# A change to a kernel

A Trainium2 kernel in Tile. Each change is traced through the code before it is run; then its result is given, and at the end why.

## The inputs

From the reference program:

~~~python
D_MODEL = 1024
BATCH = 1
SEQ = 1024
DEPTH = 2
CHUNK = 64
SB_HEADS = 8
SB_HEAD_DIM = D_MODEL // 16
SB_WIDTH = SB_HEADS * SB_HEAD_DIM
SB_BLOCK = 128
HG_HEAD_DIM = D_MODEL // 8
HG_HEADS = 4
HG_WIDTH = HG_HEADS * HG_HEAD_DIM
HG_CHUNK = CHUNK // 4
MIX_WIDTH = SB_WIDTH + HG_WIDTH
IN_WIDTH = 3 * SB_WIDTH + 4 * HG_WIDTH
SPLIT_POINTS = (SB_WIDTH, 2 * SB_WIDTH, 3 * SB_WIDTH,
                3 * SB_WIDTH + HG_WIDTH, 3 * SB_WIDTH + 2 * HG_WIDTH,
                3 * SB_WIDTH + 3 * HG_WIDTH)
CONV_WIDTH = 31
D_FF = 4 * D_MODEL
N_AB = (DEPTH + 1) // 2
N_CONV = DEPTH // 2
RMS_EPS = 1e-6
LN_EPS = 1e-5
kernel_name = "hybrid_stickbreak_hgrn2_conformer_trunk"
_first_inputs = setup_inputs
_narrow_inputs = setup_inputs
~~~

The reference program's inputs, by name, type and shape:

~~~text
x: float32 [1, 1024, 1024]
norm_mix_g: float32 [2, 1024]
norm_ffn_g: float32 [2, 1024]
w_in_ab: float32 [1, 1024, 3584]
w_out_ab: float32 [1, 1024, 1024]
hg_lb_logits: float32 [3, 512]
hg_norm_g: float32 [1, 4, 128]
conv_w_glu: float32 [1, 1024, 2048]
conv_b_glu: float32 [1, 2048]
conv_w_dw: float32 [1, 31, 1024]
conv_b_dw: float32 [1, 1024]
conv_ln_g: float32 [1, 1024]
conv_ln_b: float32 [1, 1024]
conv_w_pw: float32 [1, 1024, 1024]
conv_b_pw: float32 [1, 1024]
w_ff1: float32 [2, 1024, 4096]
w_ff2: float32 [2, 4096, 1024]
final_norm_g: float32 [1024]
~~~

## The kernel

This version passes the check below. Lines that stand in the diff are not repeated here, as marked.

~~~python
from contextlib import ExitStack
import concourse.bass as bass
import concourse.tile as tile
from concourse import mybir
from concourse.masks import make_identity
from concourse._compat import with_exitstack
F32 = mybir.dt.float32
F32R = mybir.dt.float32r
BF16 = mybir.dt.bfloat16
AF = mybir.ActivationFunctionType
ALU = mybir.AluOpType
PSUM = bass.MemoryType.PSUM
P = 128
D = 1024
T = 1024
H = 512
KT = D // P
# ... lines 18 to 23 stand in the diff
V_BGLU, V_DW, V_BDW, V_LNG, V_LNB, V_BPW, V_FIN = 48, 64, 312, 320, 328, 336, 344
NV = 352
@with_exitstack
def kernel_body(
    ctx: ExitStack,
    tc: tile.TileContext,
    xT: bass.AP,
    vecs: bass.AP,
    w_in: bass.AP,
    w_out: bass.AP,
    w_glu: bass.AP,
    w_pw: bass.AP,
    w_ff1: bass.AP,
    w_ff2: bass.AP,
    out: bass.AP,
):
    nc = tc.nc
    PE, ACT, DVE, POOL = nc.tensor, nc.scalar, nc.vector, nc.gpsimd
# ... lines 42 to 48 stand in the diff
    nc.scalar.dma_start(vec, vecs)
    ident = const.tile([P, P], F32, name="ident")
    make_identity(nc, ident)
    ones = const.tile([P, P], F32, name="ones")
    DVE.memset(ones, 1.0)
    nhalf = const.tile([P, 4], F32, name="nhalf")
    POOL.memset(nhalf, -0.5)
    o_dram = [tc.dram_tile([P, T], F32, name=f"o_dram{i}") for i in range(KT)]
    def panel(src, n):
        raw = wp.tile([P, KT * P], F32, tag="wraw", name="wraw", bufs=2)
        nc.sync.dma_start(raw[:, :n], src)
        hl = wp.tile([P, 2, KT * P], F32R, tag="whl", name="whl")
        with tc.high_priority(offset=PRIO):
            ACT.activation(hl[:, 0, :n], raw[:, :n], AF.Copy)
            DVE.tensor_tensor(hl[:, 1, :n], raw[:, :n], hl[:, 0, :n].bitcast(F32), ALU.subtract)
        return hl
    def gemm(ps, hl, mov, koff=0, start=True, stop=True):
        n = len(mov)
        for k in range(n):
            c = slice((k + koff) * P, (k + koff + 1) * P)
            hi, lo = mov[k]
            PE.matmul(ps, hl[:, 0, c], hi, start=start and k == 0, stop=False)
            PE.matmul(ps, hl[:, 0, c], lo, start=False, stop=False)
            PE.matmul(ps, hl[:, 1, c], hi, start=False, stop=stop and k == n - 1)
    def stats(pool, tag, src, count, eps, dst):
        ps = pool.tile([P, H], F32, tag=tag, name="st")
        for c in range(4):
            PE.matmul(ps[:, 2 * c:2 * c + 2], src[:, c * P:(c + 1) * P], ones[:, 0:2],
                      start=True, stop=True, skip_group_check=True)
        m = tp.tile([P, 4], F32, tag="st_m", name="st_m")
        DVE.tensor_scalar(m, ps[:, 0:8:2], 1.0 / count, eps, ALU.mult, ALU.add)
        r = tp.tile([P, 4], F32, tag="st_r", name="st_r")
        POOL.tensor_tensor(r, m, nhalf, ALU.pow)
        t = tp.tile([P, 4], F32, tag="st_t", name="st_t")
        DVE.tensor_tensor(t, r, r, ALU.mult)
        DVE.tensor_tensor(t, t, m, ALU.mult)
        DVE.tensor_scalar(t, t, -0.5, 1.5, ALU.mult, ALU.add)
        DVE.tensor_tensor(r, r, t, ALU.mult)
        pb = pool.tile([P, H], F32, tag=tag, name="stb")
        for c in range(4):
            dg = tp.tile([P, P], F32, tag="st_dg", name="st_dg")
            DVE.tensor_scalar(dg, ident, r[:, c:c + 1], None, ALU.mult)
            PE.matmul(pb[:, c * P:(c + 1) * P], ones, dg, start=True, stop=True, skip_group_check=True)
        ACT.activation(dst, pb, AF.Copy)
    def colsum_sq(src, each=None):
        acc = tp.tile([P, H], F32, tag="acc", name="acc", bufs=1)
        for k in range(KT):
            x = src(k)
            if each is not None:
                each(k, x)
            if k == 0:
                ACT.activation(acc, x, AF.Square)
            else:
                sq = tp.tile([P, H], F32, tag="sq", name="sq")
# ... lines 103 to 111 stand in the diff
    def utile(name):
# ... lines 113 to 134 stand in the diff
    mx = wk.tile([P, 4], F32, name="lbmx")
    ex = wk.tile([P, 3, 4], F32, name="lbex")
    DVE.tensor_tensor(mx, lg[:, 0], lg[:, 1], ALU.max)
    DVE.tensor_tensor(mx, mx, lg[:, 2], ALU.max)
    for r in range(3):
        DVE.tensor_tensor(ex[:, r], lg[:, r], mx, ALU.subtract)
    ACT.activation(ex, ex, AF.Exp)
    DVE.tensor_tensor(mx, ex[:, 0], ex[:, 1], ALU.add)
    DVE.tensor_tensor(mx, mx, ex[:, 2], ALU.add)
    DVE.reciprocal(mx, mx)
    DVE.tensor_tensor(lb, ex[:, 0], mx, ALU.mult)
    DVE.tensor_scalar(lbc, lb, -1.0, 1.0, ALU.mult, ALU.add)
    identb = wk.tile([P, P], BF16, name="identb")
    DVE.tensor_copy(identb, ident)
    negm = wk.tile([P, P], BF16, name="negm")
    POOL.memset(negm, 0.0)
    POOL.affine_select(negm, negm, pattern=[[-1, P]], compare_op=ALU.is_gt, fill=-1e30,
                       base=0, channel_multiplier=1)
    cmask = wk.tile([P, P], F32, name="cmask")
    POOL.memset(cmask, 1.0)
    POOL.affine_select(cmask, cmask, pattern=[[1, P]], compare_op=ALU.is_ge, fill=0.0,
                       base=0, channel_multiplier=-1)
# ... lines 157 to 387 stand in the diff
            ps = pm.tile([P, H], F32, tag="mm", name="mm")
            gemm(ps, hl, u)
            d = hs(hf)(n)
            with tc.high_priority(offset=PRIO):
                if bias is None:
# ... lines 393 to 413 stand in the diff
    cv = ctx.enter_context(tc.tile_pool(name="cv", bufs=1))
    pm2 = ctx.enter_context(tc.tile_pool(name="pm2", bufs=1, space=PSUM))
    def mm():
        return pm2.tile([P, H], F32, tag="mm2", name="mm2", bufs=4)
    def rt():
        return tq.tile([P, H], F32, tag="rbc", name="rbc", bufs=2)
# ... lines 420 to 432 stand in the diff
        for f0 in range(0, FT, GF):
            hid = []
            for f in range(f0, f0 + GF):
                hl = panel(w_ff1[layer, f], D)
                ps = mm()
                gemm(ps, hl, u)
                with tc.high_priority(offset=PRIO):
                    t = tq.tile([P, H], F32, tag="relu", name="relu")
                    ACT.activation(t, ps, AF.Relu)
                    hh = hid_p.tile([P, 2, H], F32R, tag="hid", name="hid")
                    ACT.activation(hh[:, 0], t, AF.Square)
                    s = tq.tile([P, H], F32, tag="sqr", name="sqr")
                    ACT.activation(s, t, AF.Square)
                    DVE.tensor_tensor(hh[:, 1], s, hh[:, 0].bitcast(F32), ALU.subtract)
                hid.append(hh)
                yield
            for n in range(KT):
                hl = panel(w_ff2[layer, n, :, f0 * P:(f0 + GF) * P], GF * P)
                ps = mm()
                gemm(ps, hl, parts(hid))
                d = hs(hf)(n)
                with tc.high_priority(offset=PRIO):
                    DVE.tensor_tensor(d, d, ps, ALU.add)
                yield
    halo = cv.tile([P, KT, HALO], F32, name="halo")
    def glu(hf, u, c):
        hl = panel(w_glu[KT + c], D)
        pg = pm.tile([P, H], F32, tag="mm", name="pg")
        gemm(pg, hl, u)
        hl = panel(w_glu[c], D)
        pa = pm.tile([P, H], F32, tag="mm", name="pa")
        gemm(pa, hl, u)
        a = cv.tile([P, HALO + H], F32, tag="ay", name="a", bufs=9)
        tg = tq.tile([P, H], F32, tag="tg", name="tg", bufs=1)
        with tc.high_priority(offset=PRIO):
            ACT.activation(tg, pg, AF.Sigmoid, bias=vec[:, V_BGLU + KT + c:V_BGLU + KT + c + 1])
            DVE.scalar_tensor_tensor(a[:, HALO:], pa, vec[:, V_BGLU + c:V_BGLU + c + 1], tg, ALU.add, ALU.mult)
            if hf == 0:
                POOL.memset(a[:, :HALO], 0.0)
                POOL.tensor_copy(halo[:, c], a[:, H:H + HALO])
            else:
                POOL.tensor_copy(a[:, :HALO], halo[:, c])
        return a
    def conv(a, c):
        y = cv.tile([P, HALO + H], F32, tag="ay", name="y", bufs=9)
        y = y[:, :H]
        w = lambda j: vec[:, V_DW + c * NTAP + j:V_DW + c * NTAP + j + 1]
        DVE.tensor_scalar(y, a[:, 0:H], w(0), vec[:, V_BDW + c:V_BDW + c + 1], ALU.mult, ALU.add)
        for j in range(1, NTAP):
            DVE.scalar_tensor_tensor(y, a[:, j:j + H], w(j), y, ALU.mult, ALU.add)
        return y
    def ln_silu(ys):
        acc = tp.tile([P, H], F32, tag="acc", name="lacc", bufs=1)
        DVE.tensor_tensor(acc, ys[0], ys[1], ALU.add)
        for c in range(2, KT):
            DVE.tensor_tensor(acc, acc, ys[c], ALU.add)
        ps = pm2.tile([P, H], F32, tag="st", name="mean")
        PE.matmul(ps, ones, acc, start=True, stop=True)
        mu = tp.tile([P, H], F32, tag="sq", name="mu")
        ACT.activation(mu, ps, AF.Copy, scale=1.0 / D)
        for c in range(KT):
            DVE.tensor_tensor(ys[c], ys[c], mu, ALU.subtract)
        r = rt()
        stats(pm2, "st", colsum_sq(lambda c: ys[c]), D, 1e-5, r)
        res = []
        for c in range(KT):
            DVE.tensor_tensor(ys[c], ys[c], r, ALU.mult)
            DVE.tensor_scalar(ys[c], ys[c], vec[:, V_LNG + c:V_LNG + c + 1],
                              vec[:, V_LNB + c:V_LNB + c + 1], ALU.mult, ALU.add)
            sg = tp.tile([P, H], F32, tag="sq", name="sg")
            ACT.activation(sg, ys[c], AF.Sigmoid)
            DVE.tensor_tensor(sg, ys[c], sg, ALU.mult)
            res.append(utile("cu"))
            split(res[c], sg)
        return parts(res)
    def pw(cu, hf):
        project(w_pw, cu, hf, V_BPW)
    def final(hf):
        r = rt()
        src = hs(hf)
        stats(pm2, "st", colsum_sq(src), D, 1e-6, r)
        for k in range(KT):
            o = tq.tile([P, H], F32, tag="sqr", name="fo")
            DVE.scalar_tensor_tensor(o, src(k), vec[:, V_FIN + k:V_FIN + k + 1], r, ALU.mult, ALU.mult)
            nc.scalar.dma_start(out[:, k, hf * H:(hf + 1) * H], o)
    def steps(gen, n=None):
        for _ in range(n if n is not None else 1000):
            if next(gen, gen) is gen:
                break
    def glu_conv(hf, u, gen, skip):
        ys = []
        for c in range(KT):
            a = glu(hf, u, c)
            ys.append(conv(a, c))
            if c >= skip:
                steps(gen, 4)
# ... lines 529 to 535 stand in the diff
    steps(m)
    ug = norm(0, V_MIX + 8)
    m = mlp(0, 1, ub)
    steps(m, 8)
    ys = glu_conv(0, ug, m, 0)
    cu = ln_silu(ys)
    steps(m)
    ug = norm(1, V_MIX + 8)
    pw(cu, 0)
    ua = mlp_norm(1, 0)
    m = mlp(1, 0, ua)
    ys = glu_conv(1, ug, m, 3)
    cu = ln_silu(ys)
    steps(m, 24)
    pw(cu, 1)
    ub = mlp_norm(1, 1)
    steps(m)
    final(0)
    m = mlp(1, 1, ub)
    steps(m)
    final(1)
def _panels(w):
    import numpy as np
    k, n = w.shape
    return np.ascontiguousarray(w.reshape(k // P, P, n // P, P).transpose(2, 1, 0, 3).reshape(n // P, P, k))
def _cols(v):
    import numpy as np
    return np.ascontiguousarray(v.reshape(-1, P).T)
# ... lines 564 to 569 stand in the diff
        _cols(a["conv_b_glu"]), dw, _cols(a["conv_b_dw"]), _cols(a["conv_ln_g"]), _cols(a["conv_ln_b"]),
        _cols(a["conv_b_pw"]), _cols(a["final_norm_g"])], axis=1)
# ... lines 572 to 578 stand in the diff
        "w_ff1": np.stack([_panels(w) for w in a["w_ff1"]]),
        "w_ff2": np.stack([_panels(w) for w in a["w_ff2"]]),
    }
def kernel(**inputs):
    import numpy as np
    import concourse.bacc as _bacc
    import concourse.tile as _tile
    from concourse import mybir as _mybir
    from concourse.bass_utils import run_bass_kernel_spmd as _run
    nc = _bacc.Bacc("TRN2", target_bir_lowering=False, num_devices=1)
    arrays = layout(inputs)
    args = [nc.dram_tensor(k, v.shape, _mybir.dt.from_np(v.dtype), kind="ExternalInput").ap()
            for k, v in arrays.items()]
    args.append(nc.dram_tensor("outT", (P, KT, T), F32, kind="ExternalOutput").ap())
    with _tile.TileContext(nc) as tc:
        kernel_body(tc, *args)
    r = _run(nc, [arrays], core_ids=[0])
    got = r.results[0]["outT"]
    return np.ascontiguousarray(got.transpose(2, 1, 0).reshape(1, T, D))
~~~

## The check

Each version is built for the chip and then run in the instruction-level simulator with its race detector on. The run must end, and the outputs must be finite and agree with the reference within bounds. A version can fail by a data race, a semaphore race, a deadlock, NaN or inf, wrong values, a read of memory that it has not written, or a refusal by the build. The simulator fills memory that was never written with NaN and refuses most reads of bytes that still belong to an earlier tile. Tile gives a tile its slot at its first write; tiles of one tag take their slots in the order in which the code first writes them, while other ready work may be reordered; a deadlock over slots is found when the kernel is built.

## Change 1, to the kernel above

~~~diff
--- before.py
+++ after.py
@@ -18,6 +18,7 @@
 FT = 32
 NTAP = 31
 HALO = NTAP - 1
+WT = 1
 GF = 8
 PRIO = 400
 V_MIX, V_FFN, V_LB, V_HGN = 0, 16, 32, 44
@@ -42,7 +43,7 @@
     const = ctx.enter_context(tc.tile_pool(name="const", bufs=1))
     wp = ctx.enter_context(tc.tile_pool(name="wp", bufs=3))
     up = ctx.enter_context(tc.tile_pool(name="up", bufs=16))
-    hx = ctx.enter_context(tc.tile_pool(name="hx", bufs=8))
+    hx = ctx.enter_context(tc.tile_pool(name="hx", bufs=2 * KT))
     tp = ctx.enter_context(tc.tile_pool(name="tp", bufs=2))
     pm = ctx.enter_context(tc.tile_pool(name="pm", bufs=2, space=PSUM))
     vec = const.tile([P, NV], F32, name="vec")
@@ -103,9 +104,6 @@
                 ACT.activation(sq, x, AF.Square)
                 DVE.tensor_tensor(acc, acc, sq, ALU.add)
         return acc
-    def split_scaled(t, x, g):
-        ACT.activation(t[:, 0], x, AF.Copy, scale=g)
-        DVE.scalar_tensor_tensor(t[:, 1], x, g, t[:, 0].bitcast(F32), ALU.mult, ALU.subtract)
     def split(t, x):
         ACT.activation(t[:, 0], x, AF.Copy)
         DVE.tensor_tensor(t[:, 1], x, t[:, 0].bitcast(F32), ALU.subtract)
@@ -113,22 +111,27 @@
         return up.tile([P, 2, H], F32R, tag="u", name=name)
     def parts(ts):
         return [(t[:, 0], t[:, 1]) for t in ts]
-    def htile(name, dtype=F32):
-        return hx.tile([P, T], dtype, tag="hx", name=name)
+    def htile(name):
+        return hx.tile([P, H], F32, tag="hx", name=name)
+    def scaled(src, gcol, r):
+        us = []
+        for k in range(KT):
+            t = tp.tile([P, H], F32, tag="sq", name="un")
+            DVE.scalar_tensor_tensor(t, src(k), vec[:, gcol + k:gcol + k + 1], r, ALU.mult, ALU.mult)
+            us.append(utile("u"))
+            split(us[k], t)
+        return parts(us)
     s1 = ctx.enter_context(ExitStack())
     wk = s1.enter_context(tc.tile_pool(name="wk", bufs=1))
     pz = s1.enter_context(tc.tile_pool(name="pz", bufs=2, space=PSUM))
-    rmix = htile("rmix")
     u0 = []
     for hf in range(2):
-        us = [utile("u") for _ in range(KT)]
-        def load(k):
-            x = wk.tile([P, T], F32, tag="ke" if k % 5 > 2 else "be", name="xk", bufs=2 if k % 5 > 2 else 3)[:, :H]
-            (nc.scalar if k % 2 else nc.sync).dma_start(x, xT[:, k, hf * H:(hf + 1) * H])
-            return x
-        acc = colsum_sq(load, lambda k, x: split_scaled(us[k], x, vec[:, V_MIX + k:V_MIX + k + 1]))
-        stats(pz, "tr", acc, D, 1e-6, rmix[:, hf * H:(hf + 1) * H])
-        u0.append(parts(us))
+        xs = [htile("xk") for _ in range(KT)]
+        for k in range(KT):
+            (nc.scalar if k % 2 else nc.sync).dma_start(xs[k], xT[:, k, hf * H:(hf + 1) * H])
+        rm = wk.tile([P, H], F32, tag="ot", name="rm", bufs=2)
+        stats(pz, "tr", colsum_sq(lambda k: xs[k]), D, 1e-6, rm)
+        u0.append(scaled(lambda k: xs[k], V_MIX, rm))
     lg = vec[:, V_LB:V_LB + 12].rearrange("p (r h) -> p r h", r=3)
     lb = const.tile([P, 4], F32, name="lb")
     lbc = const.tile([P, 4], F32, name="lbc")
@@ -157,231 +160,220 @@
     cm = cmask.rearrange("p (b s) -> p b s", s=32)
     POOL.affine_select(cm, cm, pattern=[[-32, 4], [0, 32]], compare_op=ALU.is_ge,
                        fill=0.0, base=0, channel_multiplier=1)
-    def panels(ns, order):
-        hls = {}
-        for i, hf in order:
-            if i not in hls:
-                hls[i] = panel(w_in[ns[i]], D)
+    N_QK, N_V, N_F, N_Q, N_I, N_G = 0, 8, 12, 16, 20, 24
+    kl = wk.tile([P, T], F32R, name="kl")
+    vh = {}
+    def v_proj(pr):
+        hl = panel(w_in[N_V + pr], D)
+        for h in range(2):
+            vh[2 * pr + h] = wk.tile([P, KT, P], F32R, tag="vh", name="vh", bufs=3)
+        for hf in range(2):
             ps = pm.tile([P, H], F32, tag="mm", name="mm")
-            gemm(ps, hls[i], u0[hf])
-            yield ns[i], hf, ps, rmix[:, hf * H:(hf + 1) * H]
-    def order(n):
-        return [(i, hf) for i in range(n) for hf in range(2)]
-    def evac(dst, ps, r):
+            gemm(ps, hl, u0[hf])
+            raw = wk.tile([P, H], F32, tag="raw", name="raw", bufs=2)
+            with tc.high_priority(offset=PRIO):
+                ACT.activation(raw, ps, AF.Copy)
+            pt = pz.tile([P, 4, P], F32, tag="tr", name="vtr")
+            for c in range(4):
+                PE.transpose(pt[:, c], raw[:, c * P:(c + 1) * P], ident)
+            for h in range(2):
+                dst = vh[2 * pr + h][:, 4 * hf:4 * hf + 4]
+                hi, lo = dst[:, :, 64 * h:64 * h + 64], dst[:, :, 64 - 64 * h:128 - 64 * h]
+                src = pt[:, :, 64 * h:64 * h + 64]
+                ACT.activation(hi, src, AF.Copy)
+                DVE.tensor_tensor(lo, src, hi.bitcast(F32), ALU.subtract)
+    def qk_proj(hd):
+        qs = wk.tile([P, T], F32R, tag="qs", name="qs", bufs=2)
+        kd = wk.tile([P, T], F32R, tag="kd", name="kd", bufs=2)
+        a, b = (slice(0, 64), slice(64, 128)) if hd % 2 == 0 else (slice(64, 128), slice(0, 64))
+        hl = panel(w_in[N_QK + hd], D)
+        for hf in range(2):
+            tk = slice(hf * H, (hf + 1) * H)
+            ps = pm.tile([P, H], F32, tag="mm", name="mm")
+            gemm(ps, hl, u0[hf])
+            with tc.high_priority(offset=PRIO):
+                ACT.activation(kd[b, tk], ps[b], AF.Copy)
+                ACT.activation(qs[a, tk], ps[a], AF.Copy)
+                DVE.tensor_tensor(kl[a, tk], ps[b], kd[b, tk].bitcast(F32), ALU.subtract)
+                DVE.tensor_tensor(qs[b, tk], ps[a], qs[a, tk].bitcast(F32), ALU.subtract)
+            nc.gpsimd.dma_start(kd[a, tk], kd[b, tk])
+        return qs, kd
+    def attn(hd, hf, qs, kd):
+        rows = slice(0, 64) if hd % 2 == 0 else slice(64, 128)
+        other = slice(64, 128) if hd % 2 == 0 else slice(0, 64)
+        ot = wk.tile([P, H], F32, tag="ot", name="ot", bufs=2)
+        av = pz.tile([P, H], F32, tag="av", name="av")
+        for g in range(2):
+            ws = []
+            for i in (4 * hf + 2 * g, 4 * hf + 2 * g + 1):
+                nk = (i + 1) * P
+                be = wk.tile([P, T], F32, tag="be", name="be", bufs=3)
+                ke = wk.tile([P, T], F32, tag="ke", name="ke", bufs=2)
+                q = slice(i * P, (i + 1) * P)
+                for c0 in range(0, nk, H):
+                    w = min(H, nk - c0)
+                    z = pz.tile([P, H], F32, tag="z", name="z")
+                    PE.matmul(z[:, :w], qs[:, q], kd[:, c0:c0 + w], start=True, stop=False)
+                    if c0 + w == nk:
+                        PE.matmul(z[:, w - P:w], identb, negm, start=False, stop=False,
+                                  skip_group_check=True)
+                    PE.matmul(z[:, :w], qs[rows, q], kl[rows, c0:c0 + w], start=False, stop=True)
+                    ACT.activation(ke[:, c0:c0 + w], z[:, :w], AF.Sigmoid, scale=-0.125)
+                    ACT.activation(be[:, c0:c0 + w], z[:, :w], AF.Sigmoid, scale=0.125)
+                kr = ke[:, 0:nk][:, ::-1]
+                DVE.tensor_tensor_scan(kr, kr, kr, 1.0, ALU.mult, ALU.min)
+                DVE.tensor_tensor(be[:, 0:nk - 1], be[:, 0:nk - 1], ke[:, 1:nk], ALU.mult)
+                ws.append(be)
+            nb = 4 * hf + 2 * g + 2
+            qo = g * 256
+            for b0 in range(nb - 2, -1, -2):
+                pt = pz.tile([P, 2, 256], F32, tag="tr", name="wtr")
+                last = b0 == nb - 2
+                for b in range(2):
+                    for i in range(2):
+                        if last and b == 1 and i == 0:
+                            continue
+                        PE.transpose(pt[:, b, i * P:(i + 1) * P],
+                                     ws[i][:, (b0 + b) * P:(b0 + b + 1) * P], ident)
+                wt = wk.tile([P, 2, 2, 256], F32R, tag="wt", name="wt", bufs=WT)
+                for bs, cs in ([(slice(0, 2), slice(0, 256))] if not last else
+                               [(slice(0, 1), slice(0, 256)), (slice(1, 2), slice(P, 256))]):
+                    ACT.activation(wt[:, 0, bs, cs], pt[:, bs, cs], AF.Copy)
+                    DVE.tensor_tensor(wt[:, 1, bs, cs], pt[:, bs, cs],
+                                      wt[:, 0, bs, cs].bitcast(F32), ALU.subtract)
+                def mul(b, part, start, stop):
+                    o = P if last and b == 1 else 0
+                    PE.matmul(av[:, qo + o:qo + 256], vh[hd][:, b0 + b, :], wt[:, part, b, o:],
+                              start=start, stop=stop, skip_group_check=not (start or stop))
+                mul(0, 0, last, False)
+                mul(1, 0, False, False)
+                mul(1, 1, False, False)
+                mul(0, 1, False, b0 == 0)
+        ACT.activation(ot[rows], av[other], AF.Copy)
+        DVE.tensor_tensor(ot[rows], av[rows], ot[rows], ALU.add)
+        nc.scalar.dma_start(o_dram[hd // 2][rows, hf * H:(hf + 1) * H], ot[rows])
+    two = lambda t: t.rearrange("p (b two) -> p b two", two=2)
+    bc = lambda t, n, s: t.unsqueeze(2).broadcast_to([P, n, s])
+    states = {}
+    def hg_proj(hd, hf, what, hl, t):
+        ps = pm.tile([P, H], F32, tag="mm", name="mm")
+        gemm(ps, hl, u0[hf])
         with tc.high_priority(offset=PRIO):
-            DVE.tensor_tensor(dst, ps, r, ALU.mult)
-    def attn_proj(pr):
-        first = [(0, 0), (1, 0), (2, 0), (0, 1), (1, 1), (2, 1)]
-        qs = wk.tile([P, 2, T], F32R, tag="qs", name="qs")
-        kd = wk.tile([P, 2, T], F32R, tag="kd", name="kd")
-        kl = htile("kl", F32R)
-        vh = wk.tile([P, KT, 2, P], F32R, tag="vh", name="vh")
-        for n, hf, ps, r in panels([pr, 4 + pr, 8 + pr], order(3) if pr else first):
-            tk = slice(hf * H, (hf + 1) * H)
-            raw = wk.tile([P, H], F32, tag="raw", name="raw", bufs=2)
-            evac(raw, ps, r)
-            a, b = slice(0, 64), slice(64, 128)
-            if n < 8:
-                t = qs if n < 4 else kd
-                ACT.activation(t[a, 0, tk], raw[a], AF.Copy)
-                ACT.activation(t[b, 1, tk], raw[b], AF.Copy)
-            if n < 4:
-                DVE.tensor_tensor(qs[b, 0, tk], raw[a], qs[a, 0, tk].bitcast(F32), ALU.subtract)
-                DVE.tensor_tensor(qs[a, 1, tk], raw[b], qs[b, 1, tk].bitcast(F32), ALU.subtract)
-            elif n < 8:
-                nc.gpsimd.dma_start(kd[b, 0, tk], kd[a, 0, tk])
-                nc.gpsimd.dma_start(kd[a, 1, tk], kd[b, 1, tk])
-                DVE.tensor_tensor(kl[a, tk], raw[a], kd[a, 0, tk].bitcast(F32), ALU.subtract)
-                DVE.tensor_tensor(kl[b, tk], raw[b], kd[b, 1, tk].bitcast(F32), ALU.subtract)
+            if what == "f":
+                t["f"] = ff = htile("hf")
+                t["k"] = kk = htile("hk")
+                ACT.activation(ff, ps, AF.Sigmoid)
+                DVE.tensor_scalar(ff, ff, lbc[:, hd:hd + 1], lb[:, hd:hd + 1], ALU.mult, ALU.add)
+                DVE.tensor_scalar(kk, ff, -1.0, 1.0, ALU.mult, ALU.add)
+            elif what == "q":
+                t["q"] = htile("hq")
+                ACT.activation(t["q"], ps, AF.Copy)
+            elif what == "i":
+                raw = wk.tile([P, H], F32, tag="raw", name="raw", bufs=2)
+                ACT.activation(raw, ps, AF.Copy)
             else:
-                pt = pz.tile([P, 4, 2, 64], F32, tag="tr", name="vtr")
-                ptf = pt.rearrange("p c h d -> p c (h d)")
-                for c in range(4):
-                    PE.transpose(ptf[:, c], raw[:, c * P:(c + 1) * P], ident)
-                dst = vh[:, 4 * hf:4 * hf + 4]
-                ACT.activation(dst[:, :, :, 0:64], pt, AF.Copy)
-                DVE.tensor_tensor(dst[:, :, :, 64:128], pt, dst[:, :, :, 0:64].bitcast(F32), ALU.subtract)
-        return qs, kd, kl, vh
-    def attn(pr, hf, qs, kd, kl, vh):
-        if True:
-            ot = wk.tile([P, H], F32, tag="ot", name="ot", bufs=2)
-            for h in range(2):
-                av = pz.tile([P, H], F32, tag="av", name="av")
-                rows = slice(64 * h, 64 * h + 64)
-                for g in range(2):
-                    ws = []
-                    for i in (4 * hf + 2 * g, 4 * hf + 2 * g + 1):
-                        nk = (i + 1) * P
-                        be = wk.tile([P, T], F32, tag="be", name="be", bufs=3)
-                        ke = wk.tile([P, T], F32, tag="ke", name="ke", bufs=2)
-                        q = slice(i * P, (i + 1) * P)
-                        for c0 in range(0, nk, H):
-                            w = min(H, nk - c0)
-                            z = pz.tile([P, H], F32, tag="z", name="z")
-                            PE.matmul(z[:, :w], qs[:, h, q], kd[:, h, c0:c0 + w], start=True, stop=False)
-                            if c0 + w == nk:
-                                PE.matmul(z[:, w - P:w], identb, negm, start=False, stop=False,
-                                          skip_group_check=True)
-                            PE.matmul(z[:, :w], qs[rows, h, q], kl[rows, c0:c0 + w], start=False, stop=True)
-                            ACT.activation(ke[:, c0:c0 + w], z[:, :w], AF.Sigmoid, scale=-0.125)
-                            ACT.activation(be[:, c0:c0 + w], z[:, :w], AF.Sigmoid, scale=0.125)
-                        kr = ke[:, 0:nk][:, ::-1]
-                        DVE.tensor_tensor_scan(kr, kr, kr, 1.0, ALU.mult, ALU.min)
-                        DVE.tensor_tensor(be[:, 0:nk - 1], be[:, 0:nk - 1], ke[:, 1:nk], ALU.mult)
-                        ws.append(be)
-                    nb = 4 * hf + 2 * g + 2
-                    qo = g * 256
-                    for b0 in range(nb - 2, -1, -2):
-                        pt = pz.tile([P, 2, 256], F32, tag="tr", name="wtr")
-                        last = b0 == nb - 2
-                        for b in range(2):
-                            for i in range(2):
-                                if last and b == 1 and i == 0:
-                                    continue
-                                PE.transpose(pt[:, b, i * P:(i + 1) * P],
-                                             ws[i][:, (b0 + b) * P:(b0 + b + 1) * P], ident)
-                        wt = wk.tile([P, 2, 2, 256], F32R, tag="wt", name="wt", bufs=2)
-                        parts = [(slice(0, 2), slice(0, 256))] if not last else \
-                                [(slice(0, 1), slice(0, 256)), (slice(1, 2), slice(P, 256))]
-                        for bs, cs in parts:
-                            ACT.activation(wt[:, 0, bs, cs], pt[:, bs, cs], AF.Copy)
-                            DVE.tensor_tensor(wt[:, 1, bs, cs], pt[:, bs, cs],
-                                              wt[:, 0, bs, cs].bitcast(F32), ALU.subtract)
-                        def mul(b, part, start, stop):
-                            o = P if last and b == 1 else 0
-                            PE.matmul(av[:, qo + o:qo + 256], vh[:, b0 + b, h, :], wt[:, part, b, o:],
-                                      start=start, stop=stop, skip_group_check=not (start or stop))
-                        mul(0, 0, last, False)
-                        mul(1, 0, False, False)
-                        mul(1, 1, False, False)
-                        mul(0, 1, False, b0 == 0)
-                tmp = wk.tile([64, H], F32, tag="avt", name="avt")
-                ACT.activation(tmp, av[64:128], AF.Copy)
-                DVE.tensor_tensor(ot[rows], av[0:64], tmp, ALU.add)
-            nc.scalar.dma_start(o_dram[pr][:, hf * H:(hf + 1) * H], ot)
-    def hg_proj(hd):
-        qd = htile("hq")
-        ff = htile("hf")
-        kk = htile("hk")
+                t["g"] = htile("hg")
+                ACT.activation(t["g"], ps, AF.Sigmoid)
+                DVE.tensor_tensor(t["g"], t["g"], ps, ALU.mult)
+        if what == "i":
+            pt = pz.tile([P, 4, P], F32, tag="tr", name="itr")
+            for c in range(4):
+                PE.transpose(pt[:, c], raw[:, c * P:(c + 1) * P], ident)
+            t["i"] = htile("hi").rearrange("p (c v) -> p c v", c=4)
+            ACT.activation(t["i"], pt, AF.Copy)
+    def hg(hd, hf, t, dst):
+        ff, kk, qd, iv = t["f"], t["k"], t["q"], t["i"]
         pp = htile("hp")
-        iv = htile("hi").rearrange("p (c v) -> p c v", c=KT)
-        gt = htile("hg")
-        for n, hf, ps, r in panels([16 + hd, 12 + hd, 20 + hd, 24 + hd], order(4)):
-            tk = slice(hf * H, (hf + 1) * H)
-            if n < 16:
-                evac(qd[:, tk], ps, r)
-                continue
-            raw = wk.tile([P, H], F32, tag="raw", name="raw", bufs=2)
-            evac(raw, ps, r)
-            if n < 20:
-                ACT.activation(raw, raw, AF.Sigmoid)
-                DVE.tensor_scalar(ff[:, tk], raw, lbc[:, hd:hd + 1], lb[:, hd:hd + 1], ALU.mult, ALU.add)
-                DVE.tensor_scalar(kk[:, tk], ff[:, tk], -1.0, 1.0, ALU.mult, ALU.add)
-            elif n < 24:
-                pt = pz.tile([P, 4, P], F32, tag="tr", name="itr")
-                for c in range(4):
-                    PE.transpose(pt[:, c], raw[:, c * P:(c + 1) * P], ident)
-                ACT.activation(iv[:, 4 * hf:4 * hf + 4], pt, AF.Copy)
-            else:
-                ACT.activation(gt[:, tk], raw, AF.Sigmoid)
-                DVE.tensor_tensor(gt[:, tk], gt[:, tk], raw, ALU.mult)
-        return qd, ff, kk, pp, iv, gt
-    def hg_pre(qd, ff, kk, pp, iv, gt):
         b16 = lambda t: t.rearrange("p (b s) -> p b s", s=16)
         POOL.memset(pp, 0.0)
         DVE.tensor_copy(b16(pp)[:, :, 0], b16(ff)[:, :, 0])
         DVE.memset(b16(ff)[:, :, 0], 0.0)
         DVE.tensor_tensor_scan(pp, ff, pp, 1.0, ALU.mult, ALU.add)
-        tot = wk.tile([P, 64], F32, tag="tot16", name="tot16")
+        tot = wk.tile([P, 32], F32, tag="tot16", name="tot16")
         DVE.tensor_copy(tot, b16(pp)[:, :, 15])
         DVE.tensor_tensor(qd, qd, pp, ALU.mult)
         DVE.reciprocal(ff, pp)
-        rtot = wk.tile([P, 32], F32, tag="rtot", name="rtot")
+        rtot = wk.tile([P, 16], F32, tag="rtot", name="rtot")
         DVE.tensor_copy(rtot, b16(ff)[:, 0::2, 15])
         DVE.tensor_tensor(ff, ff, kk, ALU.mult)
-        two = lambda t: t.rearrange("p (b two) -> p b two", two=2)
         b32 = lambda t: t.rearrange("p (b two s) -> p b two s", two=2, s=16)
-        bc = lambda t, n, s: t.unsqueeze(2).broadcast_to([P, n, s])
-        DVE.tensor_tensor(b32(qd)[:, :, 0], b32(qd)[:, :, 0], bc(rtot, 32, 16), ALU.mult)
-        DVE.tensor_tensor(b32(ff)[:, :, 0], b32(ff)[:, :, 0], bc(two(tot)[:, :, 0], 32, 16), ALU.mult)
+        DVE.tensor_tensor(b32(qd)[:, :, 0], b32(qd)[:, :, 0], bc(rtot, 16, 16), ALU.mult)
+        DVE.tensor_tensor(b32(ff)[:, :, 0], b32(ff)[:, :, 0], bc(two(tot)[:, :, 0], 16, 16), ALU.mult)
         tots = [tot]
         for lv in range(3):
-            n = 32 >> lv
-            t = wk.tile([P, n], F32, tag=f"tot{n}", name="tot")
-            DVE.tensor_tensor(t, two(tots[-1])[:, :, 0], two(tots[-1])[:, :, 1], ALU.mult)
-            tots.append(t)
-        st = wk.tile([P, P], F32, tag="state", name="state")
-        return st, tots
-    def hg(hd, hf, pre, qd, ff, kk, pp, iv, gt):
-        st, tots = pre
-        tot = tots[0]
-        two = lambda t: t.rearrange("p (b two) -> p b two", two=2)
-        bc = lambda t, n, s: t.unsqueeze(2).broadcast_to([P, n, s])
-        if True:
-            tk = slice(hf * H, (hf + 1) * H)
-            sT = wk.tile([P, 4, P], F32, tag="sT", name="sT")
-            def scores(kt):
-                z = pz.tile([P, 4, P], F32, tag="z", name="zs")
-                for c in range(4):
-                    cc = slice(hf * H + c * P, hf * H + (c + 1) * P)
-                    PE.matmul(z[:, c], kt[:, cc], qd[:, cc], start=True, stop=True, skip_group_check=True)
-                return z
-            z = scores(ff)
-            DVE.tensor_tensor(sT, z, cmask.unsqueeze(1).broadcast_to([P, 4, P]), ALU.mult)
-            tv = two(tot[:, 32 * hf:32 * hf + 32])
-            w32 = lambda t: t[:, tk].rearrange("p (b s) -> p b s", s=32)
-            DVE.tensor_tensor(w32(qd), w32(qd), bc(tv[:, :, 0], 16, 32), ALU.mult)
-            DVE.tensor_tensor(w32(ff), w32(ff), bc(tv[:, :, 1], 16, 32), ALU.mult)
-            for lv in (1, 2):
-                s = 16 << lv
-                z = scores(ff)
-                for b in range(0, P, 2 * s):
-                    ACT.activation(sT[b:b + s, :, b + s:b + 2 * s], z[b:b + s, :, b + s:b + 2 * s], AF.Copy)
-                nb = H // (2 * s)
-                qv = qd[:, tk].rearrange("p (b two s) -> p b two s", two=2, s=s)
-                kv = ff[:, tk].rearrange("p (b two s) -> p b two s", two=2, s=s)
-                tv = two(tots[lv][:, hf * 2 * nb:(hf + 1) * 2 * nb])
-                DVE.tensor_tensor(qv[:, :, 1], qv[:, :, 1], bc(tv[:, :, 0], nb, s), ALU.mult)
-                DVE.tensor_tensor(kv[:, :, 0], kv[:, :, 0], bc(tv[:, :, 1], nb, s), ALU.mult)
-            pt = pz.tile([P, 4, P], F32, tag="tr", name="ktr")
+            n = 16 >> lv
+            x = wk.tile([P, n], F32, tag=f"tot{n}", name="tot")
+            DVE.tensor_tensor(x, two(tots[-1])[:, :, 0], two(tots[-1])[:, :, 1], ALU.mult)
+            tots.append(x)
+        sT = tp.tile([P, H], F32, tag="acc", name="sT", bufs=1).rearrange("p (c q) -> p c q", c=4)
+        def scores():
+            z = pz.tile([P, 4, P], F32, tag="z", name="zs")
             for c in range(4):
-                PE.transpose(pt[:, c], ff[:, hf * H + c * P:hf * H + (c + 1) * P], ident)
-            kn = wk.tile([P, 4, P], F32, tag="kn", name="kn")
-            ACT.activation(kn, pt, AF.Copy)
-            av = pz.tile([P, 4, P], F32, tag="av", name="ho")
-            for c in range(4):
-                ch = 4 * hf + c
-                cc = slice(ch * P, (ch + 1) * P)
-                PE.matmul(av[:, c], iv[:, ch], sT[:, c], start=True, stop=ch == 0)
-                if ch > 0:
-                    PE.matmul(av[:, c], st, qd[:, cc], start=False, stop=True)
-                if ch < 7:
-                    kp = pz.tile([P, P], F32, tag="tr", name="kvp")
-                    PE.matmul(kp, kn[:, c], iv[:, ch], start=True, stop=True)
-                    if ch == 0:
-                        DVE.tensor_copy(st, kp)
-                    else:
-                        DVE.scalar_tensor_tensor(st, st, tots[3][:, ch:ch + 1], kp, ALU.mult, ALU.add)
-            avf = av.rearrange("p c q -> p (c q)")
-            sq = tp.tile([P, H], F32, tag="sq", name="hsq")
-            ACT.activation(sq, avf, AF.Square)
-            rh = wk.tile([P, H], F32, tag="hrh", name="hrh")
-            stats(pz, "tr", sq, P, 1e-6, rh)
-            ot = wk.tile([P, H], F32, tag="ot", name="hot", bufs=2)
-            DVE.scalar_tensor_tensor(ot, avf, vec[:, V_HGN + hd:V_HGN + hd + 1], rh, ALU.mult, ALU.mult)
-            DVE.tensor_tensor(ot, ot, gt[:, tk], ALU.mult)
-            nc.scalar.dma_start(o_dram[4 + hd][:, tk], ot)
-    ht = []
+                cc = slice(c * P, (c + 1) * P)
+                PE.matmul(z[:, c], ff[:, cc], qd[:, cc], start=True, stop=True, skip_group_check=True)
+            return z
+        z = scores()
+        DVE.tensor_tensor(sT, z, cmask.unsqueeze(1).broadcast_to([P, 4, P]), ALU.mult)
+        w32 = lambda t: t.rearrange("p (b s) -> p b s", s=32)
+        DVE.tensor_tensor(w32(qd), w32(qd), bc(two(tot)[:, :, 0], 16, 32), ALU.mult)
+        DVE.tensor_tensor(w32(ff), w32(ff), bc(two(tot)[:, :, 1], 16, 32), ALU.mult)
+        for lv in (1, 2):
+            s = 16 << lv
+            z = scores()
+            for b in range(0, P, 2 * s):
+                ACT.activation(sT[b:b + s, :, b + s:b + 2 * s], z[b:b + s, :, b + s:b + 2 * s], AF.Copy)
+            nb = H // (2 * s)
+            qv = qd.rearrange("p (b two s) -> p b two s", two=2, s=s)
+            kv = ff.rearrange("p (b two s) -> p b two s", two=2, s=s)
+            tv = two(tots[lv])
+            DVE.tensor_tensor(qv[:, :, 1], qv[:, :, 1], bc(tv[:, :, 0], nb, s), ALU.mult)
+            DVE.tensor_tensor(kv[:, :, 0], kv[:, :, 0], bc(tv[:, :, 1], nb, s), ALU.mult)
+        pt = pz.tile([P, 4, P], F32, tag="tr", name="ktr")
+        for c in range(4):
+            PE.transpose(pt[:, c], ff[:, c * P:(c + 1) * P], ident)
+        kn = wk.tile([P, H], F32, tag="raw", name="kn", bufs=2).rearrange("p (c d) -> p c d", c=4)
+        ACT.activation(kn, pt, AF.Copy)
+        n = 4 if hf == 0 else 3
+        kv = pz.tile([P, 4, P], F32, tag="tr", name="kv")
+        for c in range(n):
+            PE.matmul(kv[:, c], kn[:, c], iv[:, c], start=True, stop=True, skip_group_check=True)
+        before = [states[hd]] if hf else [None]
+        st = wk.tile([P, 4, P], F32, tag="state", name="state", bufs=2)
+        for c in range(n):
+            if before[-1] is None:
+                DVE.tensor_copy(st[:, c], kv[:, c])
+            else:
+                DVE.scalar_tensor_tensor(st[:, c], before[-1], tots[3][:, c:c + 1], kv[:, c], ALU.mult, ALU.add)
+            before.append(st[:, c])
+        states[hd] = st[:, 3]
+        av = pz.tile([P, 4, P], F32, tag="av", name="ho")
+        for c in range(4):
+            PE.matmul(av[:, c], iv[:, c], sT[:, c], start=True, stop=before[c] is None)
+            if before[c] is not None:
+                PE.matmul(av[:, c], before[c], qd[:, c * P:(c + 1) * P], start=False, stop=True)
+        avf = av.rearrange("p c q -> p (c q)")
+        sq = tp.tile([P, H], F32, tag="sq", name="hsq")
+        ACT.activation(sq, avf, AF.Square)
+        rh = wk.tile([P, H], F32, tag="ot", name="hrh", bufs=2)
+        stats(pz, "tr", sq, P, 1e-6, rh)
+        DVE.scalar_tensor_tensor(rh, avf, vec[:, V_HGN + hd:V_HGN + hd + 1], rh, ALU.mult, ALU.mult)
+        DVE.tensor_tensor(rh, rh, t["g"], ALU.mult)
+        dst(rh)
+    ht = [[None] * KT, [None] * KT]
     def hs(hf):
-        return lambda k: ht[k][:, hf * H:(hf + 1) * H]
-    def load_o(hf):
-        us = [None] * KT
-        for k in (4, 0, 5, 1, 6, 2, 7, 3):
+        return lambda k: ht[hf][k]
+    def o_out(k, hf):
+        def put(t):
+            nc.scalar.dma_start(o_dram[k][:, hf * H:(hf + 1) * H], t)
+        return put
+    def load_o(hf, ks):
+        us = {}
+        for k in ks:
             raw = wp.tile([P, KT * P], F32, tag="wraw", name="oraw", bufs=2)
             nc.scalar.dma_start(raw[:, :H], o_dram[k][:, hf * H:(hf + 1) * H])
             us[k] = utile("ou")
             split(us[k], raw[:, :H])
-        return parts(us)
+        return us
     def project(w, u, hf, bias=None):
         for n in range(KT):
             hl = panel(w[n], D)
@@ -393,21 +385,47 @@
                     DVE.tensor_tensor(d, d, ps, ALU.add)
                 else:
                     DVE.scalar_tensor_tensor(d, ps, vec[:, bias + n:bias + n + 1], d, ALU.add, ALU.add)
-    def load_x(n):
-        ht.append(htile("ht"))
-        nc.scalar.dma_start(ht[n], xT[:, n])
-    for i in range(4):
-        t = attn_proj(i)
-        attn(i, 0, *t)
-        attn(i, 1, *t)
-        t = hg_proj(i)
-        st = hg_pre(*t)
-        hg(i, 0, st, *t)
-        if i == 3:
-            for k in range(KT):
-                load_x(k)
-            project(w_out, load_o(0), 0)
-        hg(i, 1, st, *t)
+    def load_x(hf):
+        for n in range(KT):
+            ht[hf][n] = htile("ht")
+            nc.scalar.dma_start(ht[hf][n], xT[:, n, hf * H:(hf + 1) * H])
+    NS = {"f": N_F, "q": N_Q, "i": N_I, "g": N_G}
+    qkt = {}
+    def head(hd):
+        qkt[hd] = qk_proj(hd)
+    def attend(hd):
+        attn(hd, 0, *qkt[hd])
+        attn(hd, 1, *qkt[hd])
+    for pr in range(3):
+        v_proj(pr)
+        head(2 * pr)
+        attend(2 * pr)
+        hl, t = {}, ({}, {})
+        for what, hf in (("f", 0), ("q", 0), ("i", 0), ("f", 1), ("q", 1), ("i", 1), ("g", 0), ("g", 1)):
+            if hf == 0:
+                hl[what] = panel(w_in[NS[what] + pr], D)
+            hg_proj(pr, hf, what, hl[what], t[hf])
+        head(2 * pr + 1)
+        hg(pr, 0, t[0], o_out(4 + pr, 0))
+        hg(pr, 1, t[1], o_out(4 + pr, 1))
+        attend(2 * pr + 1)
+    v_proj(3)
+    head(6)
+    attend(6)
+    head(7)
+    attend(7)
+    t = ({}, {})
+    ou = [None, None]
+    for hf in range(2):
+        for what in "fqig":
+            hg_proj(3, hf, what, panel(w_in[NS[what] + 3], D), t[hf])
+    for hf in range(2):
+        ou[hf] = load_o(hf, (0, 1, 2, 4, 5, 6, 3))
+        ou[hf][7] = utile("ou")
+        hg(3, hf, t[hf], lambda x: split(ou[hf][7], x))
+        ou[hf] = parts([ou[hf][k] for k in range(KT)])
+        load_x(hf)
+    project(w_out, ou[0], 0)
     s1.close()
     tq = ctx.enter_context(tc.tile_pool(name="tq", bufs=2))
     hid_p = ctx.enter_context(tc.tile_pool(name="hid", bufs=9))
@@ -420,13 +438,7 @@
     def norm(hf, gcol):
         r = rt()
         stats(pm2, "st", colsum_sq(hs(hf)), D, 1e-6, r)
-        us = []
-        for k in range(KT):
-            t = tp.tile([P, H], F32, tag="sq", name="un")
-            DVE.scalar_tensor_tensor(t, hs(hf)(k), vec[:, gcol + k:gcol + k + 1], r, ALU.mult, ALU.mult)
-            us.append(utile("u"))
-            split(us[k], t)
-        return parts(us)
+        return scaled(hs(hf), gcol, r)
     def mlp_norm(layer, hf):
         return norm(hf, V_FFN + 8 * layer)
     def mlp(layer, hf, u):
@@ -529,7 +541,7 @@
         steps(gen, 4 * skip)
         return ys
     ua = mlp_norm(0, 0)
-    project(w_out, load_o(1), 1)
+    project(w_out, ou[1], 1)
     m = mlp(0, 0, ua)
     steps(m, 16)
     ub = mlp_norm(0, 1)
@@ -564,6 +576,11 @@
 def layout(inputs):
     import numpy as np
     a = {k: np.asarray(v) for k, v in inputs.items()}
+    cols = []
+    for hd in range(8):
+        qk = [np.arange(64) + 64 * hd, np.arange(64) + 512 + 64 * hd]
+        cols += qk if hd % 2 == 0 else qk[::-1]
+    cols = np.concatenate(cols + [np.arange(512) + c for c in (1024, 2048, 1536, 2560, 3072)])
     dw = a["conv_w_dw"][0].T.reshape(KT, P, NTAP).transpose(1, 0, 2).reshape(P, KT * NTAP)
     vecs = np.concatenate([
         _cols(a["norm_mix_g"]), _cols(a["norm_ffn_g"]), _cols(a["hg_lb_logits"]), _cols(a["hg_norm_g"]),
@@ -572,7 +589,7 @@
     return {
         "xT": np.ascontiguousarray(a["x"][0].T.reshape(KT, P, T).transpose(1, 0, 2)),
         "vecs": np.ascontiguousarray(vecs),
-        "w_in": _panels(a["w_in_ab"][0]),
+        "w_in": _panels(a["w_in_ab"][0][:, cols]),
         "w_out": _panels(a["w_out_ab"][0]),
         "w_glu": _panels(a["conv_w_glu"][0]),
         "w_pw": _panels(a["conv_w_pw"][0]),
~~~

### Trace

1. The hunks in order.
 - `WT = 1` is new. `hx` goes from 8 slots of [P, T] to 16 slots of [P, H].
 - `split_scaled` goes; `htile` becomes [P, H] F32; `scaled` is new (tags `sq`, `u`).
 - Prologue: `xs` tiles (`hx`), `rm` (tag `ot`), statistics in `pz` tag `tr`.
 - Attention: `v_proj`, `qk_proj`, `attn` per head; one `kl` tile; `vh` bufs=3; `qs`/`kd` bufs=2; `wt` bufs=WT.
 - HGRN: `hg_proj`, `hg` per half; tags `tot16`, `rtot`, `tot{n}`, `state`, `acc`, `raw`, `ot`; banks `z`, `tr`, `av`.
 - `ht` per half, `load_o` with a key list, `load_x` per half, new main order, `ou[0]`/`ou[1]`.
 - `norm` uses `scaled`; `project(w_out, ou[1], 1)`; `layout` permutes `w_in` columns.

2. Does the column permutation match the panel numbers? For even heads the order is q(64), k(64); for odd heads it is k, q. That gives 8 × 128 = 1024 columns, panels 0..7. Then come 1024 (v) at panel 8, 2048 at 12, 1536 at 16, 2560 at 20 and 3072 at 24. The removed code used panels 12+hd (column 1536) as q and 16+hd (2048) as f. The new `N_F, N_Q = 12, 16` follow the swap. The total is 28 panels, so the indexing closes.

3. Are the score operands right? For head 0, a = 0:64 and b = 64:128, with q on `ps[a]` and k on `ps[b]`. `kd[b]` is k's high part and a DMA copies it to `kd[a]`; `qs[a]` is q high, `qs[b]` q low. The full matmul gives (q_hi + q_lo)·k_hi, and `qs[rows]` with `kl[rows]`, rows = a, adds q_hi·k_lo. Head 1 mirrors this. Each DVE subtraction has one PSUM input and one SBUF input, both starting on the same partitions. It closes.

4. Can `kl`, a single tile, be overwritten too early? `head(1)` writes rows 64:128 while head 0 used 0:64, and `head(2)` writes 0:64 after `attend(0)` in program order. Tile tracks the write-after-read edge. For `vh`, bufs=3: `v_proj(1)` follows `attend(1)`, so tiles 0 and 1 can be released before the fourth first write. It closes.

5. Does `wt` with one slot stall? Each trip writes `wt`, multiplies four times, and never reads an older one. On the last-block trip `wt[:, :, 1, 0:128]` is not written, but `mul` takes `o = P` there, so only 128: is read. The output: for odd heads hi lies in columns 64:128 of `vh`, giving `av[rows]` hi and `av[other]` lo. It closes.

6. Do `hx` and `up` run out at the end? Before `hg(3, 0)` ten tiles are live (f, k, q, i, g twice); `pp` makes 11. `load_x(0)` takes five free slots, and the last three need tiles released by `hg(3, 0)`, all of whose readers are earlier. `hg(3, 1)` leaves room likewise for the second eight. In `up`, 16 `u0` tiles are last read by `hg_proj(3, 1, "g")`, before `ou` is first written. Both close.

7. Space in `wk`, per partition: `kl` +4 KiB, `vh` +4, `wt` −4, `avt` −2, `state` +3.5, `sT`, `kn`, `hrh` −6 together. `hx` stays 32 KiB. There is no growth worth summing.

8. What do the `tot` tags do? The pool is `wk`, `bufs=1`. In `hg`: `tot = wk.tile([P, 32], F32, tag="tot16", name="tot16")`, first written by `DVE.tensor_copy(tot, b16(pp)[:, :, 15])`. Then the loop: `n = 16 >> lv`, `x = wk.tile([P, n], F32, tag=f"tot{n}", name="tot")`. By hand: lv 0 gives n = 16, tag `tot16`; lv 1 gives 8, tag `tot8`; lv 2 gives 4, tag `tot4`. At lv 0 the tag is the one `tot` holds.

9. Can that one slot be shared? The lv 0 write is `DVE.tensor_tensor(x, two(tots[-1])[:, :, 0], two(tots[-1])[:, :, 1], ALU.mult)` with `tots[-1]` = `tot`. `x` needs the only `tot16` slot at this first write. That slot is free only when `tot` is released, and the release depends on every accessor of `tot`, this same instruction among them. The instruction thus waits for a release that waits for the instruction. Later readers of `tot` (`bc(two(tot)[:, :, 0], 16, 32)`) hold it too.

10. Does the earlier code have the same collision, and how did it pass? There `n = 32 >> lv` gave `tot32`, `tot16`, `tot8`, so the clash came at lv 1. That write read `tots[1]` in `tot32`, not `tot`. All remaining readers of `tot` (the `w32` scalings in both halves) need z scores and `tot` but not the lv 1 result, so the scheduler could place them first and release the slot. After the change no ordering exists, because the reader is the blocked instruction itself.

11. Remaining `hg` code: `tots[3]` has 4 columns, one per 128-token chunk; with hf 1, n = 3 and `st[:, 3]` is unwritten but never read, since `before` holds indices 0..3 only. `sT` in tag `acc` has no overlapping `colsum_sq` reader. No further fault.

12. Forecast: the `tot16` self-wait arises at the first `hg(0, 0, ...)` on every schedule, independent of data. It is met when slots are assigned during the build, ahead of any numeric check. The expected result is a deadlock over slots.

Verdict before the run: it deadlocks (chance of passing: 4 in 100).

### Result

The version deadlocked.

~~~text
DeadlockException: Deadlock detected!
Tile tot_1062 (needed by I-1063, InstTensorTensor from kernel.py::306) is waiting for a slot of tag 'tot16' of pool 'wk' (bufs=1); all of that tag's slots are held by tot16_1053.
Tile mm_1577 (needed by I-1578, InstMatmult from kernel.py::71) is waiting for a slot of tag 'mm' (without tag= or offset=, a tile's tag is its name) of pool 'pm' (bufs=2); all of that tag's slots are held by mm_1498, mm_1534.
Tile whl_1940 (needed by I-1941, InstActivation from kernel.py::63) is waiting for a slot of tag 'whl' (without tag= or offset=, a tile's tag is its name) of pool 'wp' (bufs=3); all of that tag's slots are held by whl_1574, whl_1873, whl_1908.
Tile wraw_2131 (needed by I-2132, InstDMACopy from kernel.py::60) is waiting for a slot of tag 'wraw' (without tag= or offset=, a tile's tag is its name) of pool 'wp' (bufs=2); all of that tag's slots are held by wraw_1938, wraw_2068.
If the tiles on a line above must be live at the same time, raise bufs= for their tag or give some of them another tag.
  line 610, in kernel: with _tile.TileContext(nc) as tc:
~~~

## Trying a fix

Steps 8 and 9 found it: tot_1062 is the loop's `x` at n = 16, tot16_1053 is `tot`, and I-1063 is the multiply that reads one and first writes the other. The mm, whl and wraw waits likely follow. `tot` needs its own tag.

~~~diff
--- before.py
+++ after.py
@@ -290,5 +290,5 @@
         DVE.memset(b16(ff)[:, :, 0], 0.0)
         DVE.tensor_tensor_scan(pp, ff, pp, 1.0, ALU.mult, ALU.add)
-        tot = wk.tile([P, 32], F32, tag="tot16", name="tot16")
+        tot = wk.tile([P, 32], F32, tag="tot32", name="tot32")
         DVE.tensor_copy(tot, b16(pp)[:, :, 15])
         DVE.tensor_tensor(qd, qd, pp, ALU.mult)
~~~

The four totals now use tot32, tot16, tot8 and tot4, so no first write needs the slot of its own input. The second half only waits for earlier readers. The four tiles hold 128 + 64 + 32 + 16 = 240 bytes per partition before padding, 64 bytes more than in the failing version. The remaining risk is a numeric or slot fault that the build never reached; recounting `hx`, `up`, `vh` and `state` shows none. Chance of passing: 85 in 100.

The patched version passed the check.

The pass confirms that giving `tot` its own tag was enough and that the full run showed no second fault; it does not prove each hunk alone, and the patched version was not run on a chip. The patch cures the fault for the check: the tags are now distinct, at 64 bytes more per partition before padding. It gives up no part of the change and no overlap, and no other printed tag needs mending.

## Why change 1 failed

The rule that decides the case: a tile gets its slot at its first write, and a slot comes free only when every accessor of its earlier tile is done. An instruction that first writes one tile of a `bufs=1` tag cannot also read the tile that holds the slot. This comes from the check's slot rule and the message.

Before the change, `n = 32 >> lv` put `tot16` at lv 1, where the write reads the `tot32` tile. The other readers of `tot` could be placed earlier.

On a chip. The build stops while the instructions are being ordered, so no program exists and nothing reaches a chip.

The trace in hindsight. Steps 8 and 9 decided it, and they hold: the self-wait that they derived is the one in the message, and separating the tags was enough for a pass. Step 10's account of why the older order passed agrees with the printed lines: the half-wise scalings need no lv 1 result; the older schedule itself is not printed. Step 7's terms recount to a net fall of 0.5 KiB in `wk`. The patched version differs from the failing one only in this tag and the tile's name, so its pass fits the closings in steps 2 to 6 and 11. The trace named no second fault, and the run showed none.

To carry over. When a change alters the tag names that a loop builds, such as `f"tot{n}"`, list every generated tag against the fixed tags of the same `bufs=1` pool. Where two match, check whether the later tile's first write reads the earlier tile, or whether any remaining reader of the earlier tile must come after that write.
